# Two transformer layers with retention, neighbourhood attention, latent attention and MLPs

A Trainium2 kernel in raw Bass, and a series of changes to it. Each change is traced through the code, then its result is given.

The kernel runs one NeuronCore as five hand-written engine queues that are ordered only by semaphore counts. The sync queue streams weight pieces into four `stage` slots. ACT copies each piece to a rounded high part and DVE subtracts that to get the low part, so that PE can multiply in high and low parts and accumulate into PSUM bank pairs which ACT or DVE empty. Both attention loops are software pipelines over 40 and 80 steps: PE scores, turns and multiplies by values, DVE takes the maximum, normalises and stores, and ACT does the exponential and the copies. The MLPs run in four chunks of sixteen units, and many SBUF buffers of different phases share the same bytes through `lay`.

## The inputs

The reference program's inputs, by name, type and shape:

~~~text
x_prompt: float32 [1, 128, 1024]
x_sample: float32 [1, 512, 1024]
state_ret_fwd: float32 [1, 1, 8, 64, 64]
state_ret_bwd: float32 [1, 1, 8, 64, 64]
cache_na_k: float32 [1, 1, 8, 128, 64]
cache_na_v: float32 [1, 1, 8, 128, 64]
cache_mla_ckv: float32 [1, 1, 128, 256]
cache_mla_kpe: float32 [1, 1, 128, 32]
c: float32 [1, 1024]
c_ctx: float32 [1024]
w_ada: float32 [2, 1024, 6144]
b_ada: float32 [2, 6144]
norm_gains: float32 [2, 4, 1024]
w_mlp_in: float32 [2, 1024, 4096]
w_mlp_out: float32 [2, 4096, 1024]
w_in_ac: float32 [1, 1024, 3584]
w_out_ac: float32 [1, 1024, 1024]
ret_decay_fwd: float32 [1, 8]
ret_decay_bwd: float32 [1, 8]
na_rpb: float32 [1, 8, 15, 31]
w_in_c: float32 [1, 1024, 672]
mla_q_norm: float32 [1, 384]
mla_kv_norm: float32 [1, 256]
w_uq: float32 [1, 384, 1536]
w_uk: float32 [1, 256, 1024]
w_uv: float32 [1, 256, 1024]
w_out_c: float32 [1, 1024, 1024]
~~~

## The kernel

This version passes the check below. Parts that the changes do not touch are left out, as marked.

~~~python
from contextlib import ExitStack
import concourse.bass as bass
from concourse import mybir
F32 = mybir.dt.float32
F32R = mybir.dt.float32r
ALU = mybir.AluOpType
ACT = mybir.ActivationFunctionType
AX = mybir.AxisListType
P = 128
D = 1024
KD = D // P
TL, TC = 512, 128
T = TL + TC
NP = 128
HALF = T // 2
ROWS, GRID_W = 8, 64
BLK = P // ROWS
NB = TL // P
HD = 64
NH = 8
NH_MLA = 16
KW = 32
NKEY = KW * ROWS
RPB_R, RPB_C = 15, 31
KQ, KKV = 3, 2
ROPE = 32
DFF = 4096
CH = 8
NCH = DFF // (CH * P)
EPS = 1e-6
MLA_SCALE = 96 ** -0.5
LN2 = 0.6931471805599453
LOWEST = -3.0e38
STAGE = 4
PIECE = 1024
SHIFT1, SCALE1, GATE1, SHIFT2, SCALE2, GATE2 = range(6)
A1, G1, A2, G2 = range(4)
ROW_GAIN, ROW_C, ROW_CTX, ROW_QN, ROW_KVN, VROWS = 0, 64, 72, 80, 83, 85
NORMS = (("in0", KD), ("y0a", KD), ("in0m", KD), ("y0m", KD), ("in1", KD), ("cq", KQ), ("ckv", KKV),
         ("y1a", KD), ("in1m", KD), ("y1m", KD))
PIECES = (("ac", 20), ("rv", 4), ("nv", 4), ("out0", 8), ("mlp0", 16 * NCH), ("in_c", 6),
          ("uq", 8), ("uk", 2), ("uv", 2), ("out1", 8), ("mlp1", 16 * NCH))
UNITS = (("ac", 20, "a"), ("out0", 8, "d"), ("mlp0", 16 * NCH, None), ("in_c", 6, "a"), ("uq", 16, "ad"),
         ("uk", 8, "a"), ("out1", 8, "d"), ("mlp1", 16 * NCH, None))
def first_of(table):
    out, at = {}, 0
    for row in table:
        out[row[0]] = at
        at += row[1]
    out["end"] = at
    return out
def evacuations():
    a = d = 0
    out = []
    for _, n, who in UNITS:
        for j in range(n):
            w = who or ("a" if j % 16 < 8 else "d")
            a += "a" in w
            d += "d" in w
            out.append((a if "a" in w else 0, d if "d" in w else 0))
    return out
NORM_AT = first_of(NORMS)
NORM_NO = {name: n for n, (name, _) in enumerate(NORMS)}
NORM_K = dict(NORMS)
PIECE_AT = first_of(PIECES)
UNIT_AT = first_of(UNITS)
EVAC = evacuations()
MOD_NO = {"in0": 0, "in0m": 1, "in1": 2, "in1m": 3}
N_NA = NH * (NB + 1)
N_MLA = NH_MLA * (NB + 1)
FIRST_KEY = (0, 64, 192, 256)
SPAN = ((0, TL), (TL, T))
def build(nc, i, o):
    top = ExitStack()
    with top:
        def sem(name):
            return top.enter_context(nc.semaphore(name))
        def sb(name, shape, dt=F32, stack=top):
            return stack.enter_context(nc.sbuf_tensor(name, shape, dt))
        def lay(offset, *rows):
            with ExitStack() as s:
                if offset:
                    sb(f"pad{len(pads)}", [P, offset * 256], stack=s)
                    pads.append(offset)
                return [sb(name, shape, dt, s) for name, shape, dt in rows]
        pads = []
        ps = top.enter_context(nc.psum_tensor("ps", [P, 8, 512], F32))
        def pair(g, rows=slice(0, P)):
            b = 2 * (g % 2)
            return ps[rows, b:b + 2, 0:HALF]
        def two(ap):
            return ap.rearrange("p (n c) -> p n c", n=2)
        xT = sb("xT", [P, KD, T])
# ... lines 94 to 116 left out
            ("edec", [P, 2, TL], F32), ("qE", [P, 2, TL], F32), ("sd", [P, 5, 512], F32),
            ("state", [P, NH, HD], F32), ("dec", [P, 16], F32), ("lg", [P, 8, 16], F32), ("kpos", [P, 2], F32),
            ("kdec", [P, 2, NH], F32), ("kd", [P, 2, P], F32), ("fin", [P, NH, HD], F32))
        bias, mask, bm, kpast, vpast, s32, pA, pTA, smA, nkt, nvs = lay(
            94, ("bias", [P, NH, ROWS, 48], F32), ("mask", [P, NB, NKEY], F32), ("bm", [P, 2, NKEY + NP], F32),
            ("kpast", [P, NH, HD], F32), ("vpast", [P, NH, HD], F32), ("s32", [P, 2, 384], F32),
            ("pA", [P, 2, 384], F32), ("pTA", [P, 2, 384], F32), ("smA", [P, 4, 2], F32),
            ("nkt", [P, NH, HD], F32), ("nvs", [P, 3, 512], F32))
        hM_hi, hM_lo, h2_hi, h2_lo, yT, r32, s2 = lay(
            0, ("hM_hi", [P, KD, T], F32R), ("hM_lo", [P, KD, T], F32R), ("h2_hi", [P, CH, T], F32R),
            ("h2_lo", [P, CH, T], F32R), ("yT", [P, KD, T], F32), ("r32", [P, 2, T], F32), ("s2", [P, 2, T], F32))
        qm, km, vm, ck_hi, ck_lo, kmas, rope, ckn = lay(
            0, ("qm", [P, NH_MLA, T], F32), ("km", [P, NH_MLA, T + NP], F32), ("vm", [P, 6, D], F32),
            ("ck_hi", [P, KKV, T + NP], F32R), ("ck_lo", [P, KKV, T + NP], F32R), ("kmas", [P, T + NP], F32),
            ("rope", [P, TL], F32), ("ckn", [P, KKV, T + NP], F32))
        [cT] = lay(40, ("cT", [P, 6, T], F32))
        pastc, tokc, rt = lay(60, ("pastc", [P, 288], F32), ("tokc", [P, 288], F32), ("rt", [P, 2, TL], F32))
        cq_hi, cq_lo = lay(88, ("cq_hi", [P, KQ, T], F32R), ("cq_lo", [P, KQ, T], F32R))
        pM, pTM, smM = lay(112, ("pM", [P, 2, T], F32), ("pTM", [P, 2, T], F32), ("smM", [P, 4, 2], F32))
        [ytok] = lay(0, ("ytok", [P, 5, D], F32))
        const_in, rows_in, x_in = sem("const_in"), sem("rows_in"), sem("x_in")
        ada_in = [sem(f"ada_in{n}") for n in range(2)]
        w_in = [sem(f"w_in{n}") for n in range(STAGE)]
        ret_in, na_in, na_bias_in, mla_in = sem("ret_in"), sem("na_in"), sem("na_bias_in"), sem("mla_in")
        stored = sem("stored")
# ... lines 142 to 169 left out
            def __init__(self, engine, name):
                self.engine, self.sem, self.n, self.at = engine, sem(name), 0, 0
            def link(self, instruction):
                self.n += 1
                instruction.then_inc(self.sem, 1)
                self.engine.wait_ge(self.sem, self.at + self.n)
# ... lines 176 to 186 left out
        AC_COLS = [0, 512, 1536, 2048, 2560]
        RV_COL, NV_COL = 1024, 3072
# ... lines 189 to 207 left out
        def piece_width(n):
            for name, k in PIECES:
                if PIECE_AT[name] <= n < PIECE_AT[name] + k:
                    if name == "in_c" and n - PIECE_AT[name] == 5:
                        return KD * 64
                    return 768 if name == "uq" else PIECE
            return PIECE
# ... lines 215 to 221 left out
            if name == "uk":
                return unit_done, UNIT_AT["uk"] + 8
            if name == "uq":
                return unit_done, UNIT_AT["uq"] + 2 * j + 2
            return unit_done, UNIT_AT[name] + j + 1
        def act_split(act, n, at=0):
            if isinstance(at, int) and n + at >= PIECE_AT["end"]:
                return
            width = piece_width(n)
            act.wait_ge(w_in[n % STAGE], 16 * (n // STAGE + 1) + at * (16 // STAGE))
            if n >= 2:
                used, count = piece_used(n - 2)
                act.wait_ge(used, count + at)
            nc.scalar.activation(w_hi[:, n % 2, 0:width], stage[:, n % STAGE, 0:width], ACT.Copy)\
                .then_inc(w_hi_done, 1)
        def dve_split(dve, n, at=0):
            if isinstance(at, int) and n + at >= PIECE_AT["end"]:
                return
            width = piece_width(n)
            dve.wait_ge(w_hi_done, n + 1 + at)
            nc.vector.tensor_tensor(w_lo[:, n % 2, 0:width], stage[:, n % STAGE, 0:width],
                                    w_hi[:, n % 2, 0:width].bitcast(F32), ALU.subtract).then_inc(w_lo_done, 1)
        block = top.enter_context(nc.Block())
        grid = lambda x: x.rearrange("(r c) d -> c r d", c=GRID_W)
        @block.sync
        def _(sp):
            def load_piece(name, j):
                n = PIECE_AT[name] + j
                src = piece_source(name, j)
                if n >= STAGE:
                    sp.wait_ge(w_lo_done, n - STAGE + 1)
                dst = stage[:, n % STAGE, 0:piece_width(n)].rearrange("p (k m) -> p k m", k=src.shape[1])
                sp.dma_start(dst, src).then_inc(w_in[n % STAGE], 16)
            def load_pieces(name):
                for j in range(dict(PIECES)[name]):
                    load_piece(name, j)
            def load_mlp(layer):
                first = PIECE_AT[f"mlp{layer}"]
                with sp.Fori(0, NCH) as c:
                    for j in range(2 * CH):
                        n = first + j
                        sp.wait_ge(w_lo_done, n - STAGE + 1 + c * (2 * CH))
                        if j < CH:
                            src = mlp_in[layer][:, :, bass.ds(c * (CH * P) + P * j, P)]
                        else:
                            src = mlp_out[layer][:, bass.ds(c * CH, CH), P * (j - CH):P * (j - CH + 1)]
                        sp.dma_start(stage[:, n % STAGE, :].rearrange("p (k m) -> p k m", k=KD), src)\
                            .then_inc(w_in[n % STAGE], 16)
            sp.dma_start(ident[:], i["c_ident"]).then_inc(const_in, 16)
            sp.dma_start(vrow[ROW_C:ROW_C + 8, :], i["c"][0].rearrange("(k p) -> k p", p=P)).then_inc(rows_in, 16)
            sp.dma_start(vrow[ROW_CTX:ROW_CTX + 8, :], i["c_ctx"].rearrange("(k p) -> k p", p=P)).then_inc(rows_in, 16)
# ... lines 273 to 326 left out
            load_mlp(0)
            load_pieces("in_c")
            sp.dma_start(pastc[:, 0:256], i["cache_mla_ckv"][0, 0]).then_inc(mla_in, 16)
            sp.dma_start(pastc[:, 256:288], i["cache_mla_kpe"][0, 0]).then_inc(mla_in, 16)
            sp.dma_start(rope[:], i["c_rope"]).then_inc(mla_in, 16)
            load_pieces("uq")
            load_pieces("uk")
            sp.wait_ge(tok_out, 1)
            sp.dma_start(o["new_mla_ckv"][0, 0], tokc[:, 0:256]).then_inc(stored, 16)
            sp.dma_start(o["new_mla_kpe"][0, 0], tokc[:, 256:288]).then_inc(stored, 16)
            load_pieces("uv")
            load_pieces("out1")
            load_mlp(1)
            for b in range(5):
                sp.wait_ge(y_out, 2 * b + 2)
            for r in range(ROWS):
                sp.dma_start(o["y_sample"][0, r * GRID_W:(r + 1) * GRID_W, :].rearrange("(b c) d -> c b d", b=NB),
# ... lines 344 to 347 left out
        def _(pe):
            mm = nc.tensor.matmul
            def free_pair(g, at=0):
                if g >= 2:
                    a, d = EVAC[g - 2]
                    if a:
                        pe.wait_ge(act_evac, a + at)
                    if d:
                        pe.wait_ge(dve_evac, d + at)
            def unit(g, n, k_tiles, m, x_hi, x_lo, at=0, half_at=0, ready=None, base=0, wide=None):
                wide = wide or m
                pe.wait_ge(w_lo_done, n + 1 + at)
# ... lines 360 to 372 left out
            def mean_square(name):
                at, no = NORM_AT[name], NORM_NO[name]
                if no:
                    pe.wait_ge(ms_out, no)
                for k in range(NORM_K[name]):
                    pe.wait_ge(sq_done, at + k + 1)
                    for s in range(2):
                        last = mm(ps[:, 4 + s, 0:HALF], ones[:], sq[:, (at + k) % 2, s * HALF:(s + 1) * HALF],
                                  start=k == 0, stop=k == NORM_K[name] - 1)
                    last.then_inc(sq_used, 1)
            def h_ready(name):
                return lambda k: pe.wait_ge(h_lo_done, KD * MOD_NO[name] + k + 1)
# ... lines 385 to 399 left out
            def turn_mod(n):
                pe.wait_ge(modrow_done, n + 1)
                if n >= 2:
                    pe.wait_ge(mod_out, n - 1)
                for j in range(4):
                    last = nc.tensor.transpose(ps[:, 6 + n % 2, 2 * j:2 * j + 2],
                                               modrow[:, n % 2, P * j:P * (j + 1)], ident[0:2, 0:2])
                last.then_inc(mod_t, 1)
# ... lines 408 to 424 left out
            V_BANKS = (4, 5, 6, 7, 0)
# ... lines 426 to 443 left out
            def ret_scores(h):
                q = oT[:, h // 2, :]
                for kt in range(5):
                    if h:
                        pe.wait_ge(sd_done, 5 * (h - 1) + kt + 1)
                    if kt < NB:
                        mm(ps[:, kt, :], kz[:, h, P * kt:P * (kt + 1)], q[:, 0:TL], start=True, stop=True)\
                            .then_inc(rs_done, 1)
                    else:
                        mm(ps[:, 6, 0:P], kz[:, h, TL:T], q[:, TL:T], start=True, stop=True).then_inc(rs_done, 1)
# ... lines 454 to 503 left out
            for m in range(4):
                nc.tensor.transpose(ps[:, m, 0:P], kpast[:, 2 * m:2 * m + 2, :].rearrange("p h d -> p (h d)"),
                                    ident[:]).then_inc(past_t, 1)
            pe.wait_ge(gn_var, 4)
            for h in range(NH):
                if h >= 4:
                    pe.wait_ge(nk_out, h - 3)
                nc.tensor.transpose(ps[:, 4 + h % 4, 0:P], kzn[:, h, TL:T], ident[:]).then_inc(nk_t, 1)
            pe.wait_ge(past_out, 4)
            pe.wait_ge(nk_out, NH)
            pe.wait_ge(nvs_done, 1)
            def na_scores(t):
                m, b, h = t // 10, t % 10 // 2, 2 * (t // 10) + t % 2
                if t >= 2:
                    pe.wait_ge(na_max, t - 1)
                q = oT[:, 4 + m, P * b:P * (b + 1)]
                if b < NB:
                    mm(ps[:, t % 2, 0:NKEY], q, kzn[:, h, FIRST_KEY[b]:FIRST_KEY[b] + NKEY], start=True, stop=True)
                    mm(ps[:, t % 2, NKEY:NKEY + NP], q, kzn[:, h, T:T + NP], start=True, stop=True).then_inc(na_s, 1)
                else:
                    mm(ps[:, t % 2, 0:TC], q, kzn[:, h, TL:T], start=True, stop=True).then_inc(na_s, 1)
            def na_turn(t):
                pe.wait_ge(na_p, t + 1)
                if t >= 2:
                    pe.wait_ge(na_pt, t - 1)
                for kt in range(3 if t % 10 < 8 else 1):
                    last = nc.tensor.transpose(ps[:, 2 + t % 2, P * kt:P * (kt + 1)],
                                               pA[:, t % 2, P * kt:P * (kt + 1)], ident[:])
                last.then_inc(na_t, 1)
            def na_values(t):
                b, h = t % 10 // 2, 2 * (t // 10) + t % 2
                pe.wait_ge(na_pt, t + 1)
                if t >= 2:
                    pe.wait_ge(na_out, t - 1)
                hs = slice(HD * h, HD * (h + 1))
                if b < NB:
                    v = [(nv[:, 0], nv[:, 1]), (nvs[:, 0], nvs[:, 1]), (nvs[:, 1], nvs[:, 2]), (nv[:, 2], nv[:, 3])][b]
                    v = [v[0][:, hs], v[1][:, hs], vpast[:, h, :]]
                else:
                    v = [nv[:, NB, hs]]
                for kt in range(len(v)):
                    last = mm(ps[0:HD, 4 + t % 2, 0:P], v[kt], pTA[:, t % 2, P * kt:P * (kt + 1)],
                              start=kt == 0, stop=kt == len(v) - 1)
                last.then_inc(na_pv, 1)
            for t in range(N_NA + 2):
                if t < N_NA:
                    na_scores(t)
                if 1 <= t <= N_NA:
                    na_turn(t - 1)
                if t >= 2:
                    na_values(t - 2)
            def project_out(layer):
                name = f"out{layer}"
                for j in range(8):
                    unit(UNIT_AT[name] + j, PIECE_AT[name] + j, KD, P, h2_hi, h2_lo,
                         ready=(lambda k: pe.wait_ge(o_lo_done, KD * layer + k + 1)) if j == 0 else None)
            def mlp(layer):
                g0, n0 = UNIT_AT[f"mlp{layer}"], PIECE_AT[f"mlp{layer}"]
                with pe.Fori(0, NCH) as c:
                    for j in range(2 * CH):
                        if j < CH:
                            ready = h_ready("in0m" if layer == 0 else "in1m") if j == 0 else None
                            unit(g0 + j, n0 + j, KD, P, hM_hi, hM_lo, at=c * (2 * CH), half_at=c * CH, ready=ready)
                        else:
                            ready = (lambda k: pe.wait_ge(h2_lo_done, layer * NCH * CH + k + 1 + c * CH)) \
                                if j == CH else None
                            unit(g0 + j, n0 + j, CH, P, h2_hi, h2_lo, at=c * (2 * CH), half_at=c * CH, ready=ready)
            pe.wait_ge(na_max, N_NA)
            pe.wait_ge(na_pt, N_NA)
            pe.wait_ge(na_out, N_NA)
            project_out(0)
            mean_square("y0a")
# ... lines 576 to 583 left out
            for k in range(KKV):
                nc.tensor.transpose(ps[:, 6, P * k:P * (k + 1)], pastc[:, P * k:P * (k + 1)], ident[:])
            nc.tensor.transpose(ps[0:ROPE, 7, 0:P], pastc[:, 256:288], ident[:]).then_inc(pc_t, 1)
            mean_square("cq")
            mean_square("ckv")
# ... lines 589 to 600 left out
            for m in range(8):
                g = g0 + m
                free_pair(g)
                for k in range(KKV):
                    wh, wl = [w[:, (n0 + k) % 2, P * m:P * (m + 1)] for w in (w_hi, w_lo)]
                    for s in range(2):
# ... lines 607 to 610 left out
                        last = mm(out, wh, xh, start=False, stop=k == KKV - 1)
                last.then_inc(unit_done, 1)
            n0 = PIECE_AT["uv"]
            pe.wait_ge(w_lo_done, n0 + 2)
# ... lines 615 to 638 left out
            def mla_turn(t):
                pe.wait_ge(m_p, t + 1)
                if t:
                    pe.wait_ge(m_pt, t)
                for kt in range(5 if t % 5 < NB else 1):
                    last = nc.tensor.transpose(ps[:, 4 + kt // 4, P * (kt % 4):P * (kt % 4 + 1)],
                                               pM[:, t % 2, P * kt:P * (kt + 1)], ident[:])
                last.then_inc(m_t, 1)
            def mla_values(t):
                h, b = t // 5, t % 5
                pe.wait_ge(m_pt, t + 1)
                if t >= 2:
                    pe.wait_ge(m_out, t - 1)
                tiles = range(5) if b < NB else (5,)
                for j, kt in enumerate(tiles):
                    last = mm(ps[0:HD, 6 + t % 2, 0:P], vm[:, kt, HD * h:HD * (h + 1)],
                              pTM[:, t % 2, P * j:P * (j + 1)], start=j == 0, stop=j == len(tiles) - 1)
                last.then_inc(m_pv, 1)
            pe.wait_ge(act_evac, EVAC[UNIT_AT["uk"] + 7][0])
            pe.wait_ge(vm_out, 12)
            pe.wait_ge(kmas_done, NH_MLA)
            pe.wait_ge(ctx_rope, 1)
            for t in range(N_MLA + 2):
                if t < N_MLA:
                    mla_scores(t)
                if 1 <= t <= N_MLA:
                    mla_turn(t - 1)
                if t >= 2:
                    mla_values(t - 2)
            pe.wait_ge(m_e, N_MLA)
            project_out(1)
            mean_square("y1a")
            mean_square("in1m")
            mlp(1)
            mean_square("y1m")
            pe.wait_ge(dve_evac, EVAC[-1][1])
            pe.wait_ge(ms_out, len(NORMS))
            pe.wait_ge(x_done, 4 * KD)
# ... lines 677 to 685 left out
        def _(act):
            chain = Chain(act, "act_chain")
            f = nc.scalar.activation
            def squares(name, src, ready):
                at, no = NORM_AT[name], NORM_NO[name]
                for k in range(NORM_K[name]):
                    ready(k)
                    if at + k >= 2:
                        act.wait_ge(sq_used, at + k - 1)
                    f(sq[:, (at + k) % 2, :], src(k), ACT.Square).then_inc(sq_done, 1)
                act.wait_ge(ms_out, no + 1)
                f(rstd[:], rstd[:], ACT.Sqrt).then_inc(root_done, 1)
            def operand(name, out):
                for k in range(KD):
                    act.wait_ge(h_full, KD * MOD_NO[name] + k + 1)
                    f(out[:, k, :], nt[:, k % 2, :], ACT.Copy).then_inc(h_hi_done, 1)
            def residual_norms(yname, src, xcount, ready):
                squares(yname, lambda k: src[:, k, :], ready)
                if xcount is not None:
                    squares(xcount[0], lambda k: xT[:, k, :], lambda k: act.wait_ge(x_done, xcount[1] + k + 1))
# ... lines 706 to 742 left out
            def ret_copy(h):
                act.wait_ge(ret_done, h + 1)
                rows = slice(64 * (h % 2), 64 * (h % 2) + 64)
                f(oT[rows, h // 2, 0:TL], ps[0:64, 4 + h % 2, :], ACT.Copy)
                f(oT[rows, h // 2, TL:T], ps[0:64, 7, 0:P], ACT.Copy).then_inc(ret_out, 1)
            for h in range(NH):
# ... lines 749 to 754 left out
                act.wait_ge(d_arg, h + 1)
                f(dmat[:, h % 2, :], dmat[:, h % 2, :], ACT.Exp).then_inc(d_exp, 1)
                if h:
                    ret_copy(h - 1)
# ... lines 759 to 762 left out
            for m in range(4):
                if m >= 2:
                    act.wait_ge(g_done, m - 1)
                f(nt[:, m % 2, :], gate[:, m, :], ACT.Exp, scale=-1.0).then_inc(g_exp, 1)
            for m in range(4):
                act.wait_ge(gn_cen, m + 1)
# ... lines 769 to 776 left out
                act.wait_ge(nk_t, h + 1)
                c = HD * (h % 2)
                f(nkt[:, h, :], ps[:, 4 + h % 4, c:c + HD], ACT.Copy).then_inc(nk_out, 1)
            def na_exp(t):
                w = 384 if t % 10 < 8 else TC
                act.wait_ge(na_max, t + 1)
                if t >= 2:
                    act.wait_ge(na_t, t - 1)
                f(pA[:, t % 2, 0:w], s32[:, t % 2, 0:w], ACT.Exp, bias=smA[:, 1, t % 2:t % 2 + 1],
                  accum_out=smA[:, 2, t % 2:t % 2 + 1]).then_inc(na_e, 1)
            def na_copy(t):
                w = 384 if t % 10 < 8 else TC
                act.wait_ge(na_t, t + 1)
                if t >= 2:
                    act.wait_ge(na_pv, t - 1)
                f(pTA[:, t % 2, 0:w], ps[:, 2 + t % 2, 0:w], ACT.Copy).then_inc(na_pt, 1)
            for t in range(N_NA + 1):
                if t < N_NA:
                    na_exp(t)
                if t:
                    na_copy(t - 1)
            def mlp(layer):
                g0, n0 = UNIT_AT[f"mlp{layer}"], PIECE_AT[f"mlp{layer}"]
                base = layer * NCH * CH
                def chunk(c):
                    at, half = c * (2 * CH), c * CH
                    for j in range(2 * CH):
                        act_split(act, n0 + j + 1, at)
                        if j < CH:
                            act.wait_ge(unit_done, g0 + j + 1 + at)
                            if not isinstance(c, int) or base + j - 1 + half > 0:
                                act.wait_ge(h2_lo_done, base + j - 1 + half)
                            f(two(r32[:, j % 2, :]), pair(g0 + j), ACT.Relu).then_inc(act_evac, 1)
                            act.wait_ge(act_evac, EVAC[g0][0] + j + half)
                            f(h2_hi[:, j, :], r32[:, j % 2, :], ACT.Square).then_inc(h2_hi_done, 1)
                chunk(0)
                with act.Fori(1, NCH - 1) as c:
                    chunk(c)
                chunk(NCH - 1)
            act.wait_ge(na_out, N_NA)
            for k in range(KD):
                f(h2_hi[:, k, :], oT[:, k, :], ACT.Copy).then_inc(o_hi_done, 1)
            for j in range(8):
                act_split(act, PIECE_AT["out0"] + j + 1)
            e0 = EVAC[UNIT_AT["out0"]][1]
# ... lines 822 to 827 left out
            for j in range(6):
                g, n = UNIT_AT["in_c"] + j, PIECE_AT["in_c"] + j
                act_split(act, n + 1)
                act.wait_ge(unit_done, g + 1)
                m = P if j < 5 else 64
                f(two(cT[0:m, j, :]), pair(g, slice(0, m)), ACT.Copy).then_inc(act_evac, 1)
            e2 = EVAC[UNIT_AT["in_c"]][0]
            act.wait_ge(pc_t, 1)
# ... lines 836 to 838 left out
            f(kmas[96:P, TL:TL + NP], ps[0:ROPE, 7, 0:P], ACT.Copy).then_inc(pc_out, 1)
            squares("cq", lambda k: cT[:, k, :], lambda k: act.wait_ge(act_evac, e2 + k))
            for k in range(KQ):
                act.wait_ge(cn_full, k + 1)
                f(cq_hi[:, k, :], nt[:, k % 2, :], ACT.Copy).then_inc(cn_hi, 1)
            squares("ckv", lambda k: cT[:, KQ + k, :], lambda k: act.wait_ge(act_evac, e2 + KQ + k))
            act.wait_ge(pc_out, 1)
            for k in range(KKV):
# ... lines 847 to 849 left out
            for h in range(NH_MLA):
                g = UNIT_AT["uq"] + h
                if h % 2 == 0:
                    act_split(act, PIECE_AT["uq"] + h // 2 + 1)
                act.wait_ge(unit_done, g + 1)
                if h == 0:
                    act.wait_ge(cn_lo, KQ)
                f(two(qm[0:64, h, :]), pair(g, slice(0, 64)), ACT.Copy, scale=MLA_SCALE)
                f(two(qm[96:P, h, :]), pair(g, slice(64, 96)), ACT.Copy, scale=MLA_SCALE).then_inc(act_evac, 1)
            act.wait_ge(tok_t, 1)
            f(tokc[:, 0:256], ps[:, 6, 0:256], ACT.Copy)
# ... lines 861 to 863 left out
            act.wait_ge(stored, 16 * 6)
            act.wait_ge(qrope_done, NH_MLA)
            act.wait_ge(km_rope, 2)
            for m in range(8):
                g = UNIT_AT["uk"] + m
                act.wait_ge(unit_done, g + 1)
                for s in range(2):
                    src = ps[64 * s:64 * s + 64, 2 * (g % 2):2 * (g % 2) + 2, 0:384]
                    last = f(km[0:64, 2 * m + s, :].rearrange("p (n c) -> p n c", n=2), src, ACT.Copy)
                last.then_inc(act_evac, 1)
            act_split(act, PIECE_AT["uv"])
            act_split(act, PIECE_AT["uv"] + 1)
            act.wait_ge(vm_done, 12)
            def mla_exp(t):
                act.wait_ge(m_max, t + 1)
                if t >= 2:
                    act.wait_ge(m_t, t - 1)
                b2 = 2 * (t % 2)
                if t % 5 < NB:
                    src, dst = ps[:, b2:b2 + 2, 0:HALF], two(pM[:, t % 2, :])
                else:
                    src, dst = ps[:, b2, 0:TC], pM[:, t % 2, 0:TC]
                f(dst, src, ACT.Exp, bias=smM[:, 0, t % 2:t % 2 + 1], accum_out=smM[:, 1, t % 2:t % 2 + 1])\
                    .then_inc(m_e, 1)
            def mla_copy(t):
                act.wait_ge(m_t, t + 1)
                if t >= 2:
                    act.wait_ge(m_pv, t - 1)
                w = T if t % 5 < NB else TC
                src = ps[:, 4:6, :].rearrange("p n c -> p (n c)")
                f(pTM[:, t % 2, 0:w], src[:, 0:w], ACT.Copy).then_inc(m_pt, 1)
            for t in range(N_MLA + 1):
                if t < N_MLA:
                    mla_exp(t)
                if t:
                    mla_copy(t - 1)
            act_split(act, PIECE_AT["out1"])
            act.wait_ge(m_out, N_MLA)
            act.wait_ge(m_pv, N_MLA)
            for k in range(KD):
                for s in range(2):
                    rows = slice(64 * s, 64 * s + 64)
# ... lines 906 to 912 left out
            mlp(1)
            residual_norms("y1m", yT, None, lambda k: act.wait_ge(dve_evac, EVAC[-1][1]))
            for j in range(10):
                b, g = j // 2, j % 2
# ... lines 917 to 919 left out
        def _(dve):
# ... lines 921 to 923 left out
            def root(name, features):
                at, no = NORM_AT[name], NORM_NO[name]
                dve.wait_ge(sq_used, at + NORM_K[name])
                ts(two(rstd[:]), ps[:, 4:6, 0:HALF], 1.0 / features, EPS, ALU.mult, ALU.add).then_inc(ms_out, 1)
                dve.wait_ge(root_done, no + 1)
                link(nc.vector.reciprocal(rstd[:], rstd[:]))
            def add_residual(name, layer, which):
                root(name, D)
                first = KD * (2 * layer + (which == G2))
                for k in range(KD):
                    if k >= 2:
                        dve.wait_ge(x_done, first + k - 1)
                    link(tt(nt[:, k % 2, :], yT[:, k, :], rstd[:], ALU.mult))
                    for g, (a, b) in enumerate(SPAN):
                        last = stt(xT[:, k, a:b], nt[:, k % 2, a:b], coef[:, layer, which, k, g:g + 1],
                                   xT[:, k, a:b], ALU.mult, ALU.add)
                    last.then_inc(x_done, 1)
            def modulate(name, layer, which, shift):
                root(name, D)
                for k in range(KD):
                    if k >= 2:
                        dve.wait_ge(h_lo_done, KD * MOD_NO[name] + k - 1)
                    link(tt(nt[:, k % 2, :], xT[:, k, :], rstd[:], ALU.mult))
                    for g, (a, b) in enumerate(SPAN):
                        last = ts(nt[:, k % 2, a:b], nt[:, k % 2, a:b], coef[:, layer, which, k, g:g + 1],
                                  mod[:, layer, 8 * shift + k, g:g + 1], ALU.mult, ALU.add)
                    last.then_inc(h_full, 1)
            def coefficients(layer):
                for g in range(2):
                    for which, part in ((A1, SCALE1), (G1, GATE1), (A2, SCALE2), (G2, GATE2)):
                        gain = vecT[:, ROW_GAIN + 32 * layer + 8 * which:ROW_GAIN + 32 * layer + 8 * which + 8]
                        m = mod[:, layer, 8 * part:8 * part + 8, g]
                        last = stt(coef[:, layer, which, :, g], m, 1.0 if which in (A1, A2) else 0.0, gain,
                                   ALU.add, ALU.mult)
                link(last)
# ... lines 959 to 1020 left out
            def decay_args(h):
                link(ts(dmat[:, h % 2, :], dist[:, 1, :], out[:, 8 + h:9 + h], None, ALU.mult))
                stt(dmat[:, h % 2, :], dist[:, 0, :], out[:, h:h + 1], dmat[:, h % 2, :], ALU.mult, ALU.add)\
                    .then_inc(d_arg, 1)
# ... lines 1025 to 1065 left out
            for m in range(4):
                if m:
                    dve.wait_ge(gn_done, m)
                dve.wait_ge(gn_mm, 2 * m + 1)
                tt(two(nt[:, 0, :]), two(oT[:, m, :]), ps[:, 4:6, 0:HALF], ALU.subtract).then_inc(gn_cen, 1)
                dve.wait_ge(gn_mm, 2 * m + 2)
                ts(two(rstd[:]), ps[:, 6:8, 0:HALF], EPS, None, ALU.add).then_inc(gn_var, 1)
                dve.wait_ge(gn_root, m + 1)
                link(nc.vector.reciprocal(rstd[:], rstd[:]))
# ... lines 1075 to 1081 left out
            def na_rowmax(t):
                w = 384 if t % 10 < 8 else TC
                n = 8 * (t // 10) + t % 10
                dve.wait_ge(na_s, t + 1)
                if t % 10 < 8:
                    dve.wait_ge(bm_done, n + 1)
                    add = bm[:, n % 2, :]
                else:
                    add = bm[:, 0, NKEY:NKEY + NP]
                if t >= 2:
                    dve.wait_ge(na_e, t - 1)
                e = t % 2
                link(nc.vector.tensor_tensor_reduce(s32[:, e, 0:w], ps[:, e, 0:w], add, 1.0, LOWEST, ALU.add, ALU.max,
                                                    smA[:, 0, e:e + 1]))
                ts(smA[:, 1, e:e + 1], smA[:, 0, e:e + 1], -1.0, None, ALU.mult).then_inc(na_max, 1)
            def na_norm(t):
                w = 384 if t % 10 < 8 else TC
                e = t % 2
                dve.wait_ge(na_e, t + 1)
                link(nc.vector.reciprocal(smA[:, 3, e:e + 1], smA[:, 2, e:e + 1]))
                ts(pA[:, e, 0:w], pA[:, e, 0:w], smA[:, 3, e:e + 1], None, ALU.mult).then_inc(na_p, 1)
            def na_store(t):
                m, b = t // 10, t % 10 // 2
                rows = slice(64 * (t % 2), 64 * (t % 2) + 64)
                dve.wait_ge(na_pv, t + 1)
                nc.vector.tensor_copy(oT[rows, 4 + m, P * b:P * (b + 1)], ps[0:64, 4 + t % 2, 0:P])\
                    .then_inc(na_out, 1)
            for t in range(N_NA + 3):
                if t < N_NA:
                    na_rowmax(t)
                if 1 <= t <= N_NA:
                    na_norm(t - 1)
                if t >= 3:
                    na_store(t - 3)
            def project_out(layer):
                for j in range(8):
                    dve_split(dve, PIECE_AT[f"out{layer}"] + j + 1)
                    g = UNIT_AT[f"out{layer}"] + j
                    dve.wait_ge(unit_done, g + 1)
                    nc.vector.tensor_copy(two(yT[:, j, :]), pair(g)).then_inc(dve_evac, 1)
            def mlp(layer):
                g0, n0 = UNIT_AT[f"mlp{layer}"], PIECE_AT[f"mlp{layer}"]
                base = layer * NCH * CH
                dve.wait_ge(y_zero, layer + 1)
                def chunk(c):
                    at, half = c * (2 * CH), c * CH
                    for j in range(2 * CH):
                        dve_split(dve, n0 + j + 1, at)
                        if j < CH:
                            dve.wait_ge(act_evac, EVAC[g0][0] + j + half)
                            tt(s2[:, j % 2, :], r32[:, j % 2, :], r32[:, j % 2, :], ALU.mult)\
                                .then_inc(chain.sem, 1)
                            dve.wait_ge(chain.sem, chain.n + j + 1 + half)
                            dve.wait_ge(h2_hi_done, base + j + 1 + half)
                            tt(h2_lo[:, j, :], s2[:, j % 2, :], h2_hi[:, j, :].bitcast(F32), ALU.subtract)\
                                .then_inc(h2_lo_done, 1)
                        else:
                            dve.wait_ge(unit_done, g0 + j + 1 + at)
                            y = two(yT[:, j - CH, :])
                            tt(y, y, pair(g0 + j), ALU.add).then_inc(dve_evac, 1)
                with dve.Fori(0, NCH - 1) as c:
                    chunk(c)
                chunk(NCH - 1)
                chain.n += NCH * CH
            project_out(0)
            add_residual("y0a", 0, G1)
            modulate("in0m", 0, A2, SHIFT2)
            mlp(0)
            add_residual("y0m", 0, G2)
# ... lines 1151 to 1163 left out
            for k in range(KKV):
# ... lines 1165 to 1167 left out
                ts(ckn[:, k, TL + NP:T + NP], nt[:, k, TL:T], gain, None, ALU.mult).then_inc(cn_full, 1)
            dve.wait_ge(act_evac, EVAC[UNIT_AT["in_c"] + 5][0])
            tt(rt[0:ROPE, 0, :], cT[0:ROPE, 5, 0:TL], rope[0:ROPE, :], ALU.mult)
            link(tt(rt[0:ROPE, 1, :], cT[ROPE:64, 5, 0:TL], rope[ROPE:64, :], ALU.mult))
            tt(kmas[64:96, 0:TL], rt[0:ROPE, 0, :], rt[0:ROPE, 1, :], ALU.add).then_inc(km_rope, 1)
            for h in range(NH_MLA):
                g = UNIT_AT["uq"] + h
                if h % 2 == 0:
                    dve_split(dve, PIECE_AT["uq"] + h // 2 + 1)
                dve.wait_ge(act_evac, EVAC[g][0])
                if h:
                    dve.wait_ge(qrope_done, h)
                for s_, (a, b) in enumerate(((0, HALF), (HALF, TL))):
                    bank = 2 * (g % 2) + s_
                    tt(rt[64:96, 0, a:b], ps[64:96, bank, 0:b - a], rope[64:96, a:b], ALU.mult)
                    last = tt(rt[64:96, 1, a:b], ps[96:P, bank, 0:b - a], rope[96:P, a:b], ALU.mult)
                last.then_inc(dve_evac, 1)
                dve.wait_ge(dve_evac, EVAC[g][1])
                tt(qm[64:96, h, 0:TL], rt[64:96, 0, :], rt[64:96, 1, :], ALU.add).then_inc(qrope_done, 1)
            dve_split(dve, PIECE_AT["uk"] + 1)
            dve_split(dve, PIECE_AT["uv"])
            dve_split(dve, PIECE_AT["uv"] + 1)
            for j in range(12):
                dve.wait_ge(vm_done, j + 1)
                if j == 0:
                    dve.wait_ge(unit_done, UNIT_AT["uq"] + NH_MLA)
                nc.vector.tensor_copy(vm[:, j // 2, 512 * (j % 2):512 * (j % 2 + 1)], ps[:, 4 + j % 4, :])\
                    .then_inc(vm_out, 1)
            def mla_rowmax(t):
                e, b2 = t % 2, 2 * (t % 2)
                dve.wait_ge(m_s, t + 1)
                if t >= 2:
                    dve.wait_ge(m_e, t - 1)
                src = ps[:, b2:b2 + 2, 0:HALF] if t % 5 < NB else ps[:, b2, 0:TC]
                nc.vector.tensor_reduce(smM[:, 0, e:e + 1], src, AX.XY if t % 5 < NB else AX.X, ALU.max,
                                        negate=True).then_inc(m_max, 1)
            def mla_norm(t):
                w, e = (T if t % 5 < NB else TC), t % 2
                dve.wait_ge(m_e, t + 1)
                link(nc.vector.reciprocal(smM[:, 2, e:e + 1], smM[:, 1, e:e + 1]))
                ts(pM[:, e, 0:w], pM[:, e, 0:w], smM[:, 2, e:e + 1], None, ALU.mult).then_inc(m_p, 1)
            def mla_store(t):
                h, b = t // 5, t % 5
                dve.wait_ge(m_pv, t + 1)
                rows = slice(64 * (h % 2), 64 * (h % 2) + 64)
                nc.vector.tensor_copy(qm[rows, h, P * b:P * (b + 1)], ps[0:64, 6 + t % 2, 0:P]).then_inc(m_out, 1)
            for t in range(N_MLA + 3):
                if t < N_MLA:
                    mla_rowmax(t)
                if 1 <= t <= N_MLA:
                    mla_norm(t - 1)
                if t >= 3:
                    mla_store(t - 3)
            dve_split(dve, PIECE_AT["out1"])
            project_out(1)
            add_residual("y1a", 1, G1)
            modulate("in1m", 1, A2, SHIFT2)
            mlp(1)
            add_residual("y1m", 1, G2)
        @block.gpsimd
        def _(pool):
# ... lines 1229 to 1241 left out
            def low_parts(name, hi, lo):
                for k in range(KD):
                    pool.wait_ge(h_hi_done, KD * MOD_NO[name] + k + 1)
                    sub(lo[:, k, :], nt[:, k % 2, :], hi[:, k, :].bitcast(F32), ALU.subtract).then_inc(h_lo_done, 1)
# ... lines 1246 to 1249 left out
            nc.gpsimd.memset(bm[:], 0.0)
            nc.gpsimd.memset(bias[:], 0.0).then_inc(bias_zero, 1)
            pool.wait_ge(na_in, 16 * 3)
            pool.wait_ge(na_bias_in, 16 * BLK * ROWS)
# ... lines 1254 to 1261 left out
            def output_low(layer, src):
                for k in range(KD):
                    pool.wait_ge(o_hi_done, KD * layer + k + 1)
                    src(k).then_inc(o_lo_done, 1)
# ... lines 1266 to 1292 left out
            def heads_low(k):
                for s in range(2):
                    rows = slice(64 * s, 64 * s + 64)
                    if s:
                        chain.link(last)
                    elif k:
                        pool.wait_ge(o_lo_done, KD + k)
                    last = sub(h2_lo[rows, k, :], qm[rows, 2 * k + s, :], h2_hi[rows, k, :].bitcast(F32), ALU.subtract)
                return last
# ... lines 1302 to 1305 left out
_INS = ["x_prompt", "x_sample", "state_ret_fwd", "state_ret_bwd", "cache_na_k", "cache_na_v", "cache_mla_ckv",
# ... lines 1307 to 1309 left out
_OUTS = [("y_prompt", (1, 128, 1024)), ("y_sample", (1, 512, 1024)), ("new_ret_fwd", (1, 1, 8, 64, 64)),
# ... lines 1311 to 1342 left out
def kernel(**inputs):
# ... lines 1344 to 1356 left out
    for name, a in arrays.items():
        feed[f"in_{name}"] = a
        ins[name] = nc.dram_tensor(f"in_{name}", a.shape, mybir.dt.from_np(a.dtype), kind="ExternalInput").ap()
    outs = {name: nc.dram_tensor(f"out_{name}", shape, F32, kind="ExternalOutput").ap() for name, shape in _OUTS}
# ... lines 1361 to 1364 left out
~~~

## The check

Each version is built for the chip and then run in the instruction-level simulator with its race detector on. The run must end, and the outputs must be finite and agree with the reference within bounds. A version can fail by a data race (a PSUM bank conflict among them), a semaphore race, a deadlock, NaN or inf, wrong values, a read of memory that it has not written, or a refusal by the build. The simulator fills memory that was never written with NaN and refuses most reads of bytes that still belong to an earlier tile.

## Change 1, to the kernel above

~~~diff
--- before.py
+++ after.py
@@ -804,8 +804,10 @@
                         act_split(act, n0 + j + 1, at)
                         if j < CH:
                             act.wait_ge(unit_done, g0 + j + 1 + at)
-                            if not isinstance(c, int) or base + j - 1 + half > 0:
+                            if base + j >= 2:
                                 act.wait_ge(h2_lo_done, base + j - 1 + half)
+                            elif not isinstance(c, int):
+                                act.wait_ge(h2_lo_done, half)
                             f(two(r32[:, j % 2, :]), pair(g0 + j), ACT.Relu).then_inc(act_evac, 1)
                             act.wait_ge(act_evac, EVAC[g0][0] + j + half)
                             f(h2_hi[:, j, :], r32[:, j % 2, :], ACT.Square).then_inc(h2_hi_done, 1)
~~~

In `act`'s `mlp`, the wait on `h2_lo_done` before each Relu becomes a static test on `base + j`, with a wait for `half` left to the looped chunks. Two things are to be checked: whether the first two Relus of layer 0's `chunk(NCH - 1)` are ordered after the last reads of their `r32` slots, and whether the looped wait for `half` can always be met.

In layer 0 `base` is 0, so `chunk(3)` at `j` 0 and 1 no longer awaits `h2_lo_done`. DVE last read those `r32` slots in chunk 2 at `j` 6 and 7, and each multiply is followed by `dve.wait_ge(chain.sem, chain.n + j + 1 + half)`, its own completion. DVE's wait for `h2_hi_done` 24 covers ACT's Square reads too. Only at `j` 15 does `dve_split` handle piece 36 + 16 + 32 = 84 and raise `w_lo_done` to 85. PE's unit for chunk 3 opens with `pe.wait_ge(w_lo_done, n + 1 + at)`, which is 85, and ACT awaits that unit as `unit_done` 77. All reads end before either Relu writes.

The looped chunks have `c` 1 and 2 and await 8 and 16. DVE raises `h2_lo_done` eight times per chunk, so chunk `c - 1` brings it to `8c`. Those increments need the Relu, Square and `act_split` calls of chunk `c - 1`, which stand earlier on ACT's queue. The wait is met, and it covers the readers at `j` 6 and 7.

Verdict: it passes the check.

Result: the version passed the check.

## Change 2, on top of change 1

~~~diff
--- before.py
+++ after.py
@@ -225,7 +225,7 @@
                 return unit_done, UNIT_AT["uq"] + 2 * j + 2
             return unit_done, UNIT_AT[name] + j + 1
         def act_split(act, n, at=0):
-            if isinstance(at, int) and n + at >= PIECE_AT["end"]:
+            if n >= PIECE_AT["end"]:
                 return
             width = piece_width(n)
             act.wait_ge(w_in[n % STAGE], 16 * (n // STAGE + 1) + at * (16 // STAGE))
@@ -235,7 +235,7 @@
             nc.scalar.activation(w_hi[:, n % 2, 0:width], stage[:, n % STAGE, 0:width], ACT.Copy)\
                 .then_inc(w_hi_done, 1)
         def dve_split(dve, n, at=0):
-            if isinstance(at, int) and n + at >= PIECE_AT["end"]:
+            if n >= PIECE_AT["end"]:
                 return
             width = piece_width(n)
             dve.wait_ge(w_hi_done, n + 1 + at)
@@ -330,10 +330,10 @@
             sp.dma_start(pastc[:, 256:288], i["cache_mla_kpe"][0, 0]).then_inc(mla_in, 16)
             sp.dma_start(rope[:], i["c_rope"]).then_inc(mla_in, 16)
             load_pieces("uq")
-            load_pieces("uk")
             sp.wait_ge(tok_out, 1)
             sp.dma_start(o["new_mla_ckv"][0, 0], tokc[:, 0:256]).then_inc(stored, 16)
             sp.dma_start(o["new_mla_kpe"][0, 0], tokc[:, 256:288]).then_inc(stored, 16)
+            load_pieces("uk")
             load_pieces("uv")
             load_pieces("out1")
             load_mlp(1)
@@ -798,7 +798,7 @@
             def mlp(layer):
                 g0, n0 = UNIT_AT[f"mlp{layer}"], PIECE_AT[f"mlp{layer}"]
                 base = layer * NCH * CH
-                def chunk(c):
+                with act.Fori(0, NCH) as c:
                     at, half = c * (2 * CH), c * CH
                     for j in range(2 * CH):
                         act_split(act, n0 + j + 1, at)
@@ -806,15 +806,11 @@
                             act.wait_ge(unit_done, g0 + j + 1 + at)
                             if base + j >= 2:
                                 act.wait_ge(h2_lo_done, base + j - 1 + half)
-                            elif not isinstance(c, int):
+                            elif j < 2:
                                 act.wait_ge(h2_lo_done, half)
                             f(two(r32[:, j % 2, :]), pair(g0 + j), ACT.Relu).then_inc(act_evac, 1)
                             act.wait_ge(act_evac, EVAC[g0][0] + j + half)
                             f(h2_hi[:, j, :], r32[:, j % 2, :], ACT.Square).then_inc(h2_hi_done, 1)
-                chunk(0)
-                with act.Fori(1, NCH - 1) as c:
-                    chunk(c)
-                chunk(NCH - 1)
             act.wait_ge(na_out, N_NA)
             for k in range(KD):
                 f(h2_hi[:, k, :], oT[:, k, :], ACT.Copy).then_inc(o_hi_done, 1)
@@ -1125,7 +1121,7 @@
                 g0, n0 = UNIT_AT[f"mlp{layer}"], PIECE_AT[f"mlp{layer}"]
                 base = layer * NCH * CH
                 dve.wait_ge(y_zero, layer + 1)
-                def chunk(c):
+                with dve.Fori(0, NCH) as c:
                     at, half = c * (2 * CH), c * CH
                     for j in range(2 * CH):
                         dve_split(dve, n0 + j + 1, at)
@@ -1141,9 +1137,6 @@
                             dve.wait_ge(unit_done, g0 + j + 1 + at)
                             y = two(yT[:, j - CH, :])
                             tt(y, y, pair(g0 + j), ALU.add).then_inc(dve_evac, 1)
-                with dve.Fori(0, NCH - 1) as c:
-                    chunk(c)
-                chunk(NCH - 1)
                 chain.n += NCH * CH
             project_out(0)
             add_residual("y0a", 0, G1)
@@ -1176,9 +1169,7 @@
                 g = UNIT_AT["uq"] + h
                 if h % 2 == 0:
                     dve_split(dve, PIECE_AT["uq"] + h // 2 + 1)
-                dve.wait_ge(act_evac, EVAC[g][0])
-                if h:
-                    dve.wait_ge(qrope_done, h)
+                dve.wait_ge(unit_done, g + 1)
                 for s_, (a, b) in enumerate(((0, HALF), (HALF, TL))):
                     bank = 2 * (g % 2) + s_
                     tt(rt[64:96, 0, a:b], ps[64:96, bank, 0:b - a], rope[64:96, a:b], ALU.mult)
~~~

Both `mlp` chunk loops become full `Fori` loops with a static end test in the splits, `load_pieces("uk")` moves after the `tokc` stores, and DVE's `uq` evacuation waits on `unit_done`. Two things are to be checked: whether the `uk` split inside ACT's `uq` loop can get its piece before `tok_out`, and whether layer 1's last `act_split` awaits a piece that is loaded.

ACT's `uq` loop at `h` 14 splits piece 106 + 8 = 114, whose load now stands behind `sp.wait_ge(tok_out, 1)`. That wait guards `tokc`, and ACT's copy into `tokc` follows the loop, which is a circle. In layer 1 at `j` 15 and `c` 3 the static test sees 142, below 190, so `act_split` awaits 16 * 36 + 48 * 4 = 768 on `w_in[2]`. Slot 2 gets 47 loads, 752. Both faults lie after head 0 of `uq`.

At head 0 `g` is 98, and DVE's new wait asks for `unit_done` 99, the same count that ACT awaits. ACT copies `pair(g, slice(64, 96))`, and DVE multiplies `ps[64:96, bank, 0:b - a]` with `bank` 0. Both engines read bank 0 on partitions 64 to 95. The diff takes out `dve.wait_ge(act_evac, EVAC[g][0])`, which held DVE until ACT's copies were done.

The Trainium skill's page "PSUM — Partial Sum Buffer" states that two engines on one bank and quadrant at once collide, reads against reads included, without arbitration. The two reads race on the chip as well.

Verdict: it fails with a data race.

Result: the version failed with a data race.

~~~text
PsumBankConflict: PSUM bank conflict (core 0): DVE READ(ps) and the earlier Activation READ(ps) both use PSUM bank 0, partitions 64-95, and nothing orders them: the earlier instruction is Activation instruction #485 and engine DVE is only synchronized with Activation instructions through #483. Two engines may not access one 2048-byte PSUM bank within the same 32-partition quadrant at the same time, reads included and whether or not their bytes overlap (here partitions 64-95 on Activation and 64-95 on DVE): the bank is one single-ported RAM per partition and the hardware does not arbitrate. On trn2 the NEFF runs to completion and NRT reports TRAINIUM_NC_ERROR_TYPE_PSUM_COLLISION (NRT_EXEC_COMPLETED_WITH_ERR, code 1004), a colliding read can return corrupted data and a colliding Activation or DVE write is mostly dropped; measured for every pairing of a PE write, an Activation read or write and a DVE read or write in one block, clean across quadrants and across banks. Order the two with a semaphore wait, or put them on different banks. (neuron-cc's scheduler fences such pairs, in a pass concourse does not run; Tile serializes the accesses to each PSUM bank.)
[cut]
~~~

## Change 3, on top of change 1

~~~diff
--- before.py
+++ after.py
@@ -806,7 +806,7 @@
                             act.wait_ge(unit_done, g0 + j + 1 + at)
                             if base + j >= 2:
                                 act.wait_ge(h2_lo_done, base + j - 1 + half)
-                            elif not isinstance(c, int):
+                            elif j < 2:
                                 act.wait_ge(h2_lo_done, half)
                             f(two(r32[:, j % 2, :]), pair(g0 + j), ACT.Relu).then_inc(act_evac, 1)
                             act.wait_ge(act_evac, EVAC[g0][0] + j + half)
~~~

In `act`'s `mlp`, the wait on `h2_lo_done` for `half` now applies whenever `j < 2` in that branch, whether `c` is an integer or a loop variable. Two things are to be checked: whether the wait for 0 in layer 0's `chunk(0)` is accepted and met at once, and whether the wait in `chunk(NCH - 1)` can be met by DVE work that precedes these Relus.

The `elif` branch is entered only when `base + j` is below 2, which is layer 0 at `j` 0 and 1; in layer 1 `base` is 32. In `chunk(0)` `c` is the integer 0 and `half` is 0, so ACT asks for `h2_lo_done` of at least 0. A count that starts at 0 satisfies this at once, and no DVE work is needed.

In `chunk(NCH - 1)` `half` is 24. DVE's `Fori(0, NCH - 1)` runs chunks 0, 1 and 2 with eight increments of `h2_lo_done` each, and the 24th is the subtract at `j` 7 of chunk 2. That step needs `w_hi_done` 77 for piece 76, `act_evac` 21 + 7 + 16 = 44 and `h2_hi_done` 24. They come from ACT's `act_split`, Relu and Square at `j` 7 of chunk 2, which ACT has issued before `chunk(3)` begins. DVE therefore reaches 24 without anything from chunk 3.

The looped chunks still await 8 and 16, reached in the same way from chunks 0 and 1. All the waits are met.

Verdict: it passes the check.

Result: the version passed the check.
